# A change to a kernel

A Trainium2 kernel in Tile. Each change is traced through the code before it is run; then its result is given, and at the end why.

## The inputs

From the reference program:

~~~python
D_MODEL = 1024
BATCH = 1
SEQ = 512
DEPTH = 2
GRID_W = 64
CTX_LEN = 256
RET_HEADS = 4
RET_QK_DIM = 64
RET_V_DIM = 128
RET_CHUNK = 128
ATT_HEADS = 4
ATT_KV_HEADS = 2
ATT_HEAD_DIM = 128
ATT_BLOCK = 128
ROPE_THETA = 10000.0
POOL_WINDOWS = (2, 4, 8, 16)
POOL_GROUP_DIM = 128
N_BRANCH = 3
BRANCH_WIDTH = 512
FFN_DIM = 3584
N_EXPERTS = 8
TOP_K = 2
NORM_EPS = 1e-6
GN_EPS = 1e-5
RET_QK_WIDTH = RET_HEADS * RET_QK_DIM
RET_WIDTH = RET_HEADS * RET_V_DIM
ATT_Q_WIDTH = ATT_HEADS * ATT_HEAD_DIM
ATT_KV_WIDTH = ATT_KV_HEADS * ATT_HEAD_DIM
POOL_WIDTH = len(POOL_WINDOWS) * POOL_GROUP_DIM
IN_SPLITS = (RET_QK_WIDTH, RET_QK_WIDTH, RET_WIDTH, RET_WIDTH, ATT_Q_WIDTH, ATT_KV_WIDTH, ATT_KV_WIDTH, POOL_WIDTH, N_BRANCH * D_MODEL)
IN_WIDTH = sum(IN_SPLITS)
kernel_name = 'hybrid_retention_gqa_pool_moe_dit'
~~~

The reference program's inputs, by name, type and shape:

~~~text
x: float32 [1, 512, 1024]
c: float32 [1, 1024]
ctx: float32 [1, 256, 1024]
c_ctx: float32 [1024]
w_ada: float32 [2, 1024, 6144]
b_ada: float32 [2, 6144]
norm_mix: float32 [2, 1024]
norm_ffn: float32 [2, 1024]
w_in: float32 [2, 1024, 6144]
ret_decay: float32 [2, 2, 4]
ret_gn: float32 [2, 512]
attn_qn: float32 [2, 128]
attn_kn: float32 [2, 128]
pool_w: float32 [2, 4, 128, 128]
pool_scale: float32 [2, 512]
w_branch: float32 [2, 3, 512, 1024]
w_out: float32 [2, 1024, 1024]
ffn_w1: float32 [1, 1024, 3584]
ffn_w3: float32 [1, 1024, 3584]
ffn_w2: float32 [1, 3584, 1024]
moe_router: float32 [1, 1024, 8]
moe_router_b: float32 [1, 8]
moe_w1: float32 [1, 8, 1024, 3584]
moe_w3: float32 [1, 8, 1024, 3584]
moe_w2: float32 [1, 8, 3584, 1024]
final_norm: float32 [1024]
~~~

## The kernel

This version passes the check below. Parts that the changes do not touch are left out, as marked.

~~~python
import math
from contextlib import ExitStack
import numpy as np
import concourse.bass as bass
import concourse.tile as tile
from concourse import mybir
from concourse.bass import ds
from concourse._compat import with_exitstack
F32 = mybir.dt.float32
F32R = mybir.dt.float32r
BF = mybir.dt.bfloat16
I32 = mybir.dt.int32
# ... lines 13 to 16 left out
PSUM = bass.MemoryType.PSUM
DRAM = bass.MemoryType.DRAM
D = 1024
L = 512
C = 256
T0 = L + C
KT = D // 128
# ... lines 24 to 31 left out
class Stream:
    def __init__(self, tc, raws, raw_bufs):
        self.nc, self.raws, self.raw_bufs = tc.nc, raws, raw_bufs
        self.items, self.halves, self.tiles = [], [], {}
# ... lines 36 to 50 left out
    def pump(self, need=0):
        nc = self.nc
        top = min(max(self.n_used + self.ahead, self.n_used + need), self.limit, len(self.halves))
        while True:
            done = self.halves[self.n_split][0] if self.n_split < len(self.halves) else len(self.items)
            while self.n_dma < min(done + self.raw_bufs, len(self.items)):
                src = self.items[self.n_dma]
                t = self.raws[self.n_dma % len(self.raws)].tile([128, 2048], F32, name="raw")
# ... lines 59 to 65 left out
            if use is not None:
# ... lines 67 to 71 left out
            hi = self.pool.tile([128, 1024], F32R, name="wh")
# ... lines 73 to 94 left out
):
    nc = tc.nc
    V, A, PE, G, SY = nc.vector, nc.scalar, nc.tensor, nc.gpsimd, nc.sync
    consts = ctx.enter_context(tc.tile_pool(name="consts", bufs=1, reuse_waits="tile"))
    rawp = ctx.enter_context(tc.tile_pool(name="rawp", bufs=2, reuse_waits="tile"))
    small = ctx.enter_context(tc.tile_pool(name="small", bufs=2, reuse_waits="tile"))
    vp = ctx.enter_context(tc.tile_pool(name="vecs", bufs=1, reuse_waits="tile"))
    dram = ctx.enter_context(tc.tile_pool(name="dram", bufs=1, space=DRAM, reuse_waits="tile"))
    def dump(name, ap):
        if dbg is not None and name in dbg:
            SY.dma_start(dbg[name], ap)
    ws = Stream(tc, [rawp], 2)
    def kview(w, a):
        return w.rearrange("(k p) m -> p k m", p=128)
    def add_cols(w, c0):
        ws.add(kview(w, 8)[:, :, c0:c0 + 256], V_COL)
    def ada_src(li, j, h):
        return kview(w_ada[li], 8)[:, 4 * h:4 * h + 4, 512 * j:512 * j + 512]
    def ada_sum(li, j, nv):
        acc = {}
        def use(h):
            def fn(raw):
                if h == 0:
                    acc["t"] = st["adap"].tile([128, 2, 512], F32, name="acc")
                w = raw.rearrange("p (k m) -> p k m", k=4)
                for kk in range(4):
                    for s in range(nv):
                        t, sk = acc["t"][:, s], scol[:, 8 * s + 4 * h + kk:8 * s + 4 * h + kk + 1]
                        if h == 0 and kk == 0:
                            V.tensor_scalar(t, w[:, kk], sk, None, op0=OP.mult)
                        else:
                            V.scalar_tensor_tensor(t, w[:, kk], sk, t, op0=OP.mult, op1=OP.add)
                return acc["t"]
            return fn
        return use
    def add_ada(li, j):
        nv = 2 if li == 0 or j < 4 else 1
        use = ada_sum(li, j, nv)
        for h in range(2):
            ws.add_use(ada_src(li, j, h), use(h))
        return nv
    WT = {}
    for nm, c0, n in (("rq", 0, 2), ("rk", 2, 2), ("rv", 4, 4), ("rg", 8, 4), ("aq", 12, 4),
                      ("ak", 16, 2), ("av", 18, 2), ("u", 20, 4), ("g", 24, 24)):
        for j in range(n):
            WT[f"{nm}{j}"] = c0 + j
    assert len(WT) == 48
    ident = consts.tile([128, 128], F32, name="ident")
    lc0 = ExitStack()
    lcp = lc0.enter_context(tc.tile_pool(name="lcp", bufs=1, reuse_waits="tile"))
    diff = lcp.tile([128, 896], F32, name="diff")
    G.iota(diff, pattern=[[1, 896]], base=-384, channel_multiplier=-1, allow_small_or_imprecise_dtypes=True)
    V.tensor_scalar(ident, diff[:, 384:512], 0.0, None, op0=OP.is_equal)
    idp1 = lcp.tile([128, 128], F32, name="idp1")
    V.tensor_scalar(idp1, ident, 1.0, None, op0=OP.add)
    ones1 = consts.tile([128, 1], F32, name="ones1")
    V.memset(ones1, 1.0)
    magic = 0x5F3759DF
    def rsqrt(out_ap, v, n, make=None):
        def tl(nm, dt):
            return make() if make else small.tile([128, n], dt, name=f"rs_{nm}{n}")
        s = tl("s", I32).bitcast(I32)
        V.tensor_scalar(s, v.bitcast(I32), 1, None, op0=OP.logical_shift_right)
        s2 = s if make else tl("t", I32)
        V.tensor_scalar(s2, s, -1, magic, op0=OP.mult, op1=OP.add)
        vh = v if make else tl("v", F32)
        V.tensor_scalar(vh, v, -0.5, None, op0=OP.mult)
        r = s2.bitcast(F32)
        if make:
            a = make()
        for it in range(3):
            if not make:
                a = tl("a", F32)
            V.tensor_mul(a, r, r)
            V.tensor_mul(a, a, vh)
            r1 = out_ap if it == 2 else r if make else tl("r", F32)
            V.scalar_tensor_tensor(r1, a, 1.5, r, op0=OP.add, op1=OP.mult)
            r = r1
    def split(hi, lo, src):
        A.activation(hi, src, AF.Copy)
        V.tensor_sub(lo, src, hi)
    units = {}
    def unit(ph, nh, fn, tag=None):
        units.setdefault(ph, []).append((nh, fn, tag))
    st = {}
    later = []
    def hook():
        if later:
            later.pop(0)()
    def nothing():
        pass
    ready = set()
    mod = [vp.tile([128, 2, 48], F32, name=f"mod{li}") for li in range(2)]
    vec = [vp.tile([128, R_N], F32, name=f"vec{li}") for li in range(2)]
# ... lines 189 to 193 left out
    g2b = vp.tile([128, D], F32, name="g2b")
    def modulation(li, which, norm_row, k0=0, k1=KT):
# ... lines 196 to 200 left out
    def ada_direct(j, raws, mid=None):
        p = st["mm"].tile([128, 512], F32, name="mm")
        for k in range(KT):
            w = raws[k // 4].rearrange("p (k m) -> p k m", k=4)[:, k % 4]
# ... lines 205 to 207 left out
        r = st["sp"].tile([2, 512], F32, name="adarow")
# ... lines 209 to 213 left out
    def ada_store(li, j, nv, p):
        V.tensor_tensor(mod[li][:, :nv, 4 * j:4 * j + 4], p,
                        vec[li][:, None, R_BADA + 4 * j:R_BADA + 4 * j + 4].to_broadcast([128, nv, 4]), op=OP.add)
    def ada_sum_unit(li, j, nv):
        def fn(hs):
            acc = hs[1]
            if li == 1 and j >= 10:
                p = st["mm"].tile([128, 512], F32, name="mm")
                PE.matmul(p, ones1.to_broadcast([128, 128]), acc[:, 0], start=True, stop=True)
                g = g2b[:, 512 * (j - 10):512 * (j - 9)]
                V.tensor_add(g, g, p)
                return
            p = st["mm"].tile([128, 512], F32, name="mm")
            for s in range(nv):
                for q in range(4):
                    PE.matmul(p[:, 4 * s + q:4 * s + q + 1], acc[:, s, 128 * q:128 * q + 128], ones1, start=True, stop=True)
            ada_store(li, j, nv, p[:, :4 * nv].rearrange("p (s q) -> p s q", q=4))
        return fn
    class Mixer:
        def __init__(self, li):
            self.li, self.T = li, (T0 if li == 0 else L)
            self.tiles = [0, 1, 2, 3] + ([4, 5] if li == 0 else [])
            self.chunks = [(0, L)] + ([(L, T0)] if li == 0 else [])
            self.raw = {}
        def proj(self, name, both):
            li = self.li
            def fn(hs):
                (wh, wl), = hs
                chunks = [(0, L), (L, T0)] if both or li == 0 else [(0, L)]
# ... lines 243 to 257 left out
        def evac(self, name, c0, c1, p, first, last):
            mt, li = st["mt"], self.li
            kind = name.rstrip("0123456789")
            if kind == "g":
# ... lines 262 to 265 left out
                if last:
                    G.dma_start(st["gsp", li][int(name[1:])], t)
                return
            if kind == "u":
                if first:
                    n = 16 + L + (16 + C if li == 0 else 0)
                    self.raw[name] = mt([128, n], F32, "ubuf")
                    G.memset(self.raw[name], 0.0)
# ... lines 274 to 310 left out
        def stat(self, sq, tiles, scale, eps, name):
# ... lines 312 to 314 left out
            for j, t in enumerate(tiles):
                PE.matmul(p[:, 0, j:j + 1], sq[:, 128 * t:128 * t + 128], ones1, start=True, stop=True)
# ... lines 317 to 331 left out
        def retention(self):
            li, T, mt = self.li, self.T, st["mt"]
            for pr in range(2):
# ... lines 335 to 341 left out
                for h in (2 * pr, 2 * pr + 1):
                    yield from self.wait(f"rv{h}", f"rg{h}")
                    r0 = 64 * (h % 2)
                    rows = slice(r0, r0 + 64)
                    p = self.to_tokens(self.raw.pop(f"rv{h}"), 6)
# ... lines 347 to 375 left out
                    def scores(kts, q0, q1):
                        p = st["s2"].tile([128, 2, 512], F32, name="s2")
                        n = q1 - q0
                        for j, kt in enumerate(kts):
# ... lines 380 to 384 left out
                        for j, kt in enumerate(kts):
# ... lines 386 to 397 left out
                    def values(po, kts, s, n, first, last):
                        for j, kt in enumerate(kts):
# ... lines 400 to 404 left out
                    for i, kts in enumerate(pairs):
# ... lines 406 to 428 left out
                    G.dma_start(st["ysp", li][0][h], y[:, :T])
                    yield
            load_y(li, self, 0)
        def attention(self):
# ... lines 433 to 435 left out
            for kv in range(2):
# ... lines 437 to 452 left out
                for h in (2 * kv, 2 * kv + 1):
# ... lines 454 to 490 left out
                    def weigh(ph, pl, t0):
                        kts = range(6) if t0 < 4 else range(4, 6)
                        p = st["s2"].tile([128, 2, 512], F32, name="s2")
                        for i, kt in enumerate(kts):
# ... lines 495 to 501 left out
                    for t in todo:
# ... lines 503 to 505 left out
                        if prev is not None:
                            if (t - 1) % 2 == 0:
                                pt = [[mt([128, 2, 256], F32R, n) for _ in range(3)] for n in ("pth", "ptl")]
# ... lines 509 to 516 left out
                    G.dma_start(st["ysp", li][1][h], y[:, :T])
                    yield
        def pooling(self):
            li, T, mt = self.li, self.T, st["mt"]
            for g, w in enumerate(WINS):
# ... lines 522 to 554 left out
                for j, (c0, c1) in enumerate(self.chunks):
# ... lines 556 to 560 left out
                G.dma_start(st["ysp", li][2][g], y[:, :T])
# ... lines 562 to 564 left out
    def load_y(li, m, b):
        st["yr"] = st["my"].tile([128, 4, m.T], F32, name="yr")
        G.dma_start(st["yr"], st["ysp", li][b].rearrange("h p t -> p h t"))
    def merge_units(li, m):
# ... lines 569 to 571 left out
        for b in range(3):
            for mq in range(2):
                ws.add(w_branch[li, b].rearrange("(k p) m -> p k m", p=128)[:, :, 512 * mq:512 * mq + 512], V_BR)
                for hf in range(2):
                    def fn(hs, b=b, mq=mq, hf=hf):
                        (wh, wl), = hs
                        mg = st["mg"]
                        if mq == 0 and hf == 0:
                            st["yh"] = [mg.tile([128, T], F32R, name="yh", bufs=5) for _ in range(4)]
                            st["yl"] = [mg.tile([128, T], F32R, name="yl", bufs=5) for _ in range(4)]
# ... lines 582 to 586 left out
                        for q in range(2):
# ... lines 588 to 590 left out
                            for c0, c1 in chunks:
# ... lines 592 to 601 left out
                                else:
                                    V.scalar_tensor_tensor(gt[:, c0:c1], gt[:, c0:c1], 1.0, pv, op0=OP.add, op1=OP.mult)
                                    (G if b == 1 else V).tensor_add(mixed[:, mt, c0:c1], mixed[:, mt, c0:c1], gt[:, c0:c1])
# ... lines 605 to 608 left out
    def out_units(li, m):
        ph = f"out{li}"
        parts = [(0, L, 0), (L, T0, 1)] if li == 0 else [(0, L // 2, 0), (L // 2, L, 0)]
        kept = {}
        def part(mt, i):
            c0, c1, s = parts[i]
# ... lines 615 to 633 left out
        def rest(hs):
# ... lines 635 to 638 left out
        unit(ph, 0, rest)
# ... lines 640 to 654 left out
    def norm_stat():
        n = L // 128
        p = st["mm"].tile([128, 512], F32, name="mm")
        for j in range(n):
            PE.matmul(p[:, j:j + 1], st["ssq"][:, 128 * j:128 * j + 128], ones1, start=True, stop=True)
        v = small.tile([128, n], F32, name=f"var{n}")
        V.tensor_scalar(v, p[:, :n], 1.0 / D, EPS, op0=OP.mult, op1=OP.add)
# ... lines 662 to 673 left out
    def norm_ctx():
        p = st["mm"].tile([128, 512], F32, name="mm")
        PE.matmul(p[:, :C], ones1.to_broadcast([128, 128]), st["ssq"][:, L:T0], start=True, stop=True)
        v = wide()
        V.tensor_scalar(v, p[:, :C], 1.0 / D, EPS, op0=OP.mult, op1=OP.add)
# ... lines 679 to 694 left out
    def ffn_units():
# ... lines 696 to 717 left out
        def down(g, hs):
            last = g == FT // GF - 1
            parts = [(0, 0, L), (1, L, T0)]
            jobs = [(mt, p) for p in parts for mt in range(KT)] if last else [(mt, p) for mt in range(KT) for p in parts]
            for mt, (s, c0, c1) in jobs:
# ... lines 723 to 733 left out
                if last:
                    square_in(mt, c0, c1)
                    hook()
                    if mt == KT - 1:
                        if s == 0:
                            ws.pump()
                        st["done"](s)
        def add_down(g):
            for j in range(GF // 2):
                r0 = (GF * g + 2 * j) * 128
                ws.add(ffn_w2[0, r0:r0 + 256].rearrange("(k p) m -> p k m", p=128), V_ROW)
            unit("ffn", GF, lambda hs: down(g, hs), "down")
        w1v, w3v = ffn_w1[0].rearrange("(k p) m -> p k m", p=128), ffn_w3[0].rearrange("(k p) m -> p k m", p=128)
        for f in range(0, FT, 2):
            ws.pair(w1v[:, :, 128 * f:128 * f + 256], w3v[:, :, 128 * f:128 * f + 256])
# ... lines 749 to 756 left out
    BOTH = ("rk", "rv", "ak", "av")
    order = ["u0 u2 rq0 rk0 rv0 rg0 g0 g2 g4 ada4 rv2 rg2 g6 ada5 g8 ada6 ak0 av0 aq0 g10 ada7 g12 ada8 g14 aq2 "
             "ada9 g16 ada10 g18 ada11 g20 g22",
             "u0 u2 rq0 rk0 rv0 rg0 g0 g2 g4 rv2 rg2 g6 g8 ak0 av0 aq0 g10 g12 g14 aq2 g16 g18 g20 g22"]
    limits = {}
    def plan_layer(li):
# ... lines 763 to 773 left out
        limits[f"mix{li}"] = len(ws.halves)
        merge_units(li, m)
        limits[f"merge{li}"] = len(ws.halves)
        out_units(li, m)
        limits[f"out{li}"] = len(ws.halves)
    plan_layer(0)
    ffn_units()
    limits["ffn"] = len(ws.halves)
    plan_layer(1)
    NCH = F // 512
    def add_w2(e, ch):
        for h in range(2):
            r0 = 512 * ch + 256 * h
            ws.add(moe_w2[0, e, r0:r0 + 256].rearrange("(k p) m -> p k m", p=128), V_ROW)
    todo = [(e, ch) for e in range(NE) for ch in range(NCH)]
    for i, (e, ch) in enumerate(todo):
        for w in (moe_w1, moe_w3):
            v = w[0, e].rearrange("(k p) m -> p k m", p=128)
            for h in range(2):
                ws.add(v[:, 4 * h:4 * h + 4, 512 * ch:512 * ch + 512], V_K4)
# ... lines 794 to 796 left out
    limits["moe"] = len(ws.halves)
    def run(ph, gen=None):
        def tick():
            if gen is not None:
                next(gen, None)
        st["tick"] = tick
        for nh, fn, tag in units[ph]:
            tick()
            fn(ws.take(nh))
            ws.pump()
        if gen is not None:
            for _ in gen:
                pass
    st["xsp"] = dram.tile([128, KT, T0], F32, name="xsp0")
    st["hS"] = dram.tile([L, D], F32, name="hS")
    st["acc"] = dram.tile([L + 128, D], F32, name="acc")
    st["lg"] = vp.tile([128, 4, NE], F32, name="lg")
    for li in range(2):
        T = T0 if li == 0 else L
        st["gsp", li] = [dram.tile([128, T], F32, name=f"gsp{li}_{j}") for j in range(24)]
        st["ysp", li] = [dram.tile([4, 128, T], F32, name=f"ysp{li}_{b}") for b in range(3)]
    rope_t = lcp.tile([128, 4, 512], F32, name="rope_t")
    st["rope_r"] = (rope_t[:, 0], rope_t[:, 1])
    st["rope_a"] = (rope_t[:, 2], rope_t[:, 3])
    ptab = lcp.tile([128, 4, 2, 8], F32, name="ptab")
    st["ptab"] = ptab
    hp0 = ExitStack()
    hpool = hp0.enter_context(tc.tile_pool(name="hpool", bufs=1, reuse_waits="tile"))
    st["hh"] = hpool.tile([128, KT, T0], F32R, name="hh")
    st["hl"] = hpool.tile([128, KT, T0], F32R, name="hl")
    wp0 = ExitStack()
    wpool = wp0.enter_context(tc.tile_pool(name="wpool", bufs=4, reuse_waits="tile"))
    st["wpool"] = wpool
    st["adap"] = wp0.enter_context(tc.tile_pool(name="adap", bufs=2, reuse_waits="tile"))
    ws.stage(wpool, 3, limits["mix0"])
    with tc.tile_pool(name="start", bufs=1, reuse_waits="tile") as sp, tc.tile_pool(name="start_ps", bufs=8, space=PSUM, reuse_waits="tile") as mm:
        st["mm"], st["sp"] = mm, sp
        xtok = sp.tile([128, 6, D], F32, name="xtok")
        crow = sp.tile([16, 128], F32, name="crow")
        A.dma_start(crow[0:8], c.rearrange("o (k p) -> (o k) p", p=128))
        A.dma_start(crow[8:16], c_ctx.rearrange("(k p) -> k p", p=128))
        raws = {}
        def load_x(t):
            SY.dma_start(xtok[:, t], x[0, 128 * t:128 * t + 128] if t < 4 else ctxt[0, 128 * t - L:128 * t - L + 128])
        def load_ada(j, h):
            r = rawp.tile([128, 2048], F32, name="raw") if (j, h) == (3, 0) else sp.tile([128, 2048], F32, name="araw", bufs=3)
            SY.dma_start(r.rearrange("p (k m) -> p k m", k=4), ada_src(0, j, h))
            raws[j, h] = r
        for t, a in ((0, (0, 0)), (1, (0, 1)), (2, (2, 0)), (3, None), (4, None), (5, (2, 1))):
            load_x(t)
            if a:
                load_ada(*a)
        vrow = sp.tile([R_N, 2, 128], F32, name="vrow")
# ... lines 850 to 852 left out
        rdb = sp.tile([128, 16], F32, name="rdb")
# ... lines 854 to 856 left out
        th = sp.tile([128, 16], F32, name="cth")
        A.activation(th, p[:, :16], AF.Tanh, scale=0.5)
        V.scalar_tensor_tensor(scol, th, 1.0, p[:, :16], op0=OP.add, op1=OP.mult)
        V.tensor_scalar(scol, scol, 0.5, None, op0=OP.mult)
        ss = sp.tile([128, 6], F32, name="ss")
        xT = sp.tile([128, KT, T0], F32, name="xT0")
        def turn(t):
            junk = sp.tile([128, D], F32, name="junk")
            A.activation(junk, xtok[:, t], AF.Square, accum_out=ss[:, t:t + 1])
# ... lines 866 to 877 left out
        for li in range(2):
# ... lines 879 to 881 left out
        ada_direct(0, [raws[0, h] for h in range(2)])
        use = ada_sum(0, 2, 2)
        use(0)(raws[2, 0])
        for t in range(1, 6):
            turn(t)
        vv = sp.tile([128, 6], F32, name="vv")
        V.tensor_scalar(vv, ss, 1.0 / D, EPS, op0=OP.mult, op1=OP.add)
        rr = sp.tile([128, 6], F32, name="rr")
        rsqrt(rr, vv, 6)
        acc2 = use(1)(raws[2, 1])
# ... lines 892 to 895 left out
        def spread_rr():
# ... lines 897 to 901 left out
            for k in range(KT):
                for s, (c0, c1) in enumerate(((0, L), (L, T0))):
                    V.tensor_mul(u[:, k, c0:c1], xT[:, k, c0:c1], rb[s])
        ada_direct(1, [raws[1, h] for h in range(2)], spread_rr)
        ada_sum_unit(0, 2, 2)([None, acc2])
        modulation(0, 0, R_NMIX, 0, 4)
        ws.pump()
# ... lines 909 to 911 left out
        A.dma_start(g2b, bass.AP(tensor=b_ada.tensor, offset=b_ada[1, 5 * D:6 * D].offset, ap=[[0, 128], [1, D]]))
        A.activation(lg2, rdb, AF.Exp)
        V.tensor_scalar(lgc, lg2, -1.0, None, op0=OP.mult)
        def norm0(k):
            for s, (c0, c1) in enumerate(((0, L), (L, T0))):
# ... lines 917 to 925 left out
        ada_direct(3, [raws[3, h] for h in range(2)])
# ... lines 927 to 929 left out
    def router_setup():
# ... lines 931 to 937 left out
        for w in range(2):
# ... lines 939 to 941 left out
            r = nrm.tile([128, D], F32, name=f"abrow{w}")
# ... lines 943 to 952 left out
        G.iota(jp, pattern=[[1, 128]], base=0, channel_multiplier=-1, allow_small_or_imprecise_dtypes=True)
        V.tensor_scalar(upper, jp, 0.0, None, op0=OP.is_gt)
        V.memset(onesb, 1.0)
        G.iota(e8, pattern=[[1, NE]], base=0, channel_multiplier=0, allow_small_or_imprecise_dtypes=True)
        G.iota(slot, pattern=[[1, SL]], base=1, channel_multiplier=0, allow_small_or_imprecise_dtypes=True)
        G.iota(tp[:, 0:1], pattern=[[1, 1]], base=0, channel_multiplier=1, allow_small_or_imprecise_dtypes=True)
# ... lines 959 to 964 left out
        zero = nrm.tile([128, D], F32, name="rowx", bufs=2)
        V.memset(zero, 0.0)
        A.dma_start(st["acc"][L:], zero)
    CAP, OVF = 128, 64
    SL = CAP + OVF
    upper = vp.tile([128, 128], BF, name="upper")
    onesb = vp.tile([128, 128], BF, name="onesb")
    e8 = vp.tile([128, NE], F32, name="e8")
    slot = vp.tile([128, SL], F32, name="slot")
    tp = vp.tile([128, 2], F32, name="tp")
    tok = vp.tile([128, 4, 4], BF, name="tok")
    top = vp.tile([128, 4, 8], F32, name="top")
    idx = vp.tile([128, 4, 8], U32, name="idx")
    def router_half(i):
# ... lines 979 to 984 left out
        for j in range(2):
# ... lines 986 to 989 left out
            junk = nrm.tile([128, D], F32, name="rowh", bufs=2)
            A.activation(junk.rearrange("p (a b) -> p a b", a=2), p, AF.Square, accum_out=ss[:, j:j + 1])
# ... lines 992 to 995 left out
        V.tensor_scalar(v, ss, 1.0 / D, EPS, op0=OP.mult, op1=OP.add)
        r = small.tile([128, 2], F32, name="rrs")
        rsqrt(r, v, 2)
        hs = [nrm.tile([128, D], F32, name="rowh", bufs=2) for _ in range(2)]
# ... lines 1000 to 1004 left out
            V.max(top[:, t], lg[:, t])
            V.max_index(idx[:, t], top[:, t], lg[:, t])
        for j in range(2):
            t = 2 * i + j
            V.scalar_tensor_tensor(hs[j], hs[j], r[:, j:j + 1], st["abrow"][1], op0=OP.mult, op1=OP.add)
            SY.dma_start(st["hS"][128 * t:128 * t + 128], hs[j])
            x_ = nrm.tile([128, D], F32, name="rowx", bufs=2)
            A.activation(x_.rearrange("p (a b) -> p a b", a=2), ps[j], AF.Copy)
            SY.dma_start(st["acc"][128 * t:128 * t + 128], x_)
    def moe():
        es = ExitStack()
# ... lines 1016 to 1022 stand in the diff
        def bank(tag):
            return pa.tile([128, 512], F32, name=tag)
        def banks(tag):
            return pa.tile([128, 2, 512], F32, name=tag)
        hS, acc, lg = st["hS"], st["acc"], st["lg"]
        idf = mo.tile([128, 4, 2], F32, name="idf")
        V.tensor_copy(idf, idx[:, :, 0:2])
        sel = mo.tile([128, 2, 4, NE], F32, name="sel")
        for j in range(2):
            V.tensor_tensor(sel[:, j], idf[:, :, j:j + 1].to_broadcast([128, 4, NE]), e8[:, None, :].to_broadcast([128, 4, NE]), op=OP.is_equal)
        selb = mo.tile([128, 4, NE], BF, name="selb")
        V.tensor_add(selb, sel[:, 0], sel[:, 1])
# ... lines 1035 to 1051 left out
        wts = mo.tile([128, 4, NE, 4], BF, name="wts")
        def weights():
            wt = mo.tile([128, 4, 2], F32, name="wt")
            ex = mo.tile([128, 4], F32, name="ex")
            V.tensor_sub(ex, top[:, :, 1], top[:, :, 0])
            A.activation(ex, ex, AF.Exp)
            V.tensor_scalar(wt[:, :, 0], ex, 1.0, None, op0=OP.add)
            V.reciprocal(wt[:, :, 0], wt[:, :, 0])
            V.tensor_mul(wt[:, :, 1], ex, wt[:, :, 0])
# ... lines 1061 to 1070 left out
        mx = ew.enter_context(tc.tile_pool(name="moex", bufs=1, side="right", reuse_waits="tile"))
        def slots_a(posv, slotv, n):
            oh = mx.tile([128, 4, SL], BF, name="oh")
# ... lines 1074 to 1076 left out
        def slots_b(oh, n, rows, wv=None):
            p = bank("tr")
            parts = [(0, min(n, 128))] + ([(128, n)] if n > 128 else [])
            res = []
            for i, (s0, s1) in enumerate(parts):
# ... lines 1082 to 1085 left out
            if wv is not None:
                weigh_slots(p, 4, oh, wv, parts)
            for i, (s0, s1) in enumerate(parts):
                m = s1 - s0
                ii = mx.tile([128, 2], I32, name=f"sli{i}", bufs=2)
# ... lines 1091 to 1093 left out
            for i, (m, ii) in enumerate(res):
                f = mx.tile([128, 2], F32, name=f"slf{i}", bufs=2)
# ... lines 1096 to 1098 left out
            return res if wv is None else (res, take_weights(p, 4, parts))
        def weigh_slots(p, c, oh, wv, parts):
            for i, (s0, s1) in enumerate(parts):
                for t in range(4):
                    PE.matmul(p[:s1 - s0, c + 4 * i:c + 4 * i + 4], oh[:, t, s0:s1], wv(t), start=(t == 0), stop=(t == 3))
        def take_weights(p, c, parts):
            got = []
            for i, (s0, s1) in enumerate(parts):
                m = s1 - s0
                w = mx.tile([128, 2], F32, name=f"slw{i}", bufs=2)
                V.tensor_copy(w[:m, 0:1], p[:m, c + 4 * i:c + 4 * i + 1])
                V.tensor_add(w[:m, 0:1], w[:m, 0:1], p[:m, c + 4 * i + 1:c + 4 * i + 2])
                V.tensor_add(w[:m, 1:2], w[:m, 0:1], p[:m, c + 4 * i + 2:c + 4 * i + 3])
                got.append(w[:, 1:2])
            return got
        def gather(res):
            out_ = []
            for i, (m, ii) in enumerate(res):
                g = mx.tile([128, D], F32, name=f"gat{i}", bufs=1)
                G.indirect_dma_start(out=g[:m], out_offset=None, in_=hS,
                                     in_offset=bass.IndirectOffsetOnAxis(ap=ii[:m, 0:1], axis=0))
                out_.append(g)
            return out_
        def turn_rows(g, m, hi, lo, qs=None):
            w = 4 if m == 128 else 8
            for q in range(KT // w) if qs is None else qs:
                p = bank("tr")
                pv = p[:, :w * m].rearrange("p (k m) -> p k m", k=w)
                for k in range(w):
                    kk = w * q + k
                    PE.transpose(pv[:, k], g[:m, 128 * kk:128 * kk + 128], ident[:m, :m])
                split(hi[:, w * q:w * q + w], lo[:, w * q:w * q + w], pv)
        def scatter(y, m, ii):
            G.indirect_dma_start(out=acc, out_offset=bass.IndirectOffsetOnAxis(ap=ii[:m, 1:2], axis=0),
# ... lines 1133 to 1153 left out
        class Expert:
            def __init__(self, e):
                self.e = e
            def prep(self, i):
# ... lines 1158 to 1166 left out
                elif i == 2:
                    self.xh = mx.tile([128, KT, 128], F32R, name="xh", bufs=2)
                    self.xl = mx.tile([128, KT, 128], F32R, name="xl", bufs=2)
                    turn_rows(self.rows[0], 128, self.xh, self.xl, [0])
                elif i == 3:
                    turn_rows(self.rows[0], 128, self.xh, self.xl, [1])
                else:
                    if e == 0:
                        p, parts = bank("tr"), [(0, 128), (128, SL)]
                        weigh_slots(p, 0, self.oh, lambda t: wts[:, t, e], parts)
                        self.w = take_weights(p, 0, parts)
                    self.xo = mx.tile([128, KT, 128], F32R, name="xo", bufs=1)
                    turn_rows(self.rows[1], OVF, self.xo[:, :, :OVF], self.xo[:, :, OVF:])
        experts = [Expert(e) for e in range(NE)]
        halved = {}
        def fold(p, n):
            t = mx.tile([OVF, 512], F32, name="fold", bufs=1)
            A.activation(t[:, :n], p[OVF:, :n], AF.Copy)
            V.tensor_add(t[:, :n], t[:, :n], p[:OVF, :n])
            return t
        def up2(W, xo, tag):
            p = bank(tag)
            n = 0
            for k in range(KT):
                for w in W[k // 2]:
                    PE.matmul(p, xo[:, k], w[:, k % 2], start=(n == 0), stop=(n == 2 * KT - 1))
                    n += 1
            return p
        def down2(y2, W, go, first, last):
            for j in range(4):
                for n in range(2):
                    for i, w in enumerate(W[j]):
                        PE.matmul(y2[:, n], go[:, j], w[:, 0, 512 * n:512 * n + 512], start=first and j == 0 and i == 0,
                                  stop=last and j == 3 and i == 1)
        def weigh(yo, y, f):
            V.scalar_tensor_tensor(yo, y, f, g2b, op0=OP.mult, op1=OP.mult)
        def finish(ex):
            (m, ii), f = ex.slots[0], ex.w[0]
            yo = mx.tile([128, D], F32, name="yo", bufs=1)
            weigh(yo, ex.y.rearrange("p a b -> p (a b)"), f)
            scatter(yo, 128, ii)
        def finish2(ex):
            (m, ii), f = ex.slots[1], ex.w[1]
            yo = mx.tile([OVF, D], F32, name="yo", bufs=1)
            for n in range(2):
                t = fold(ex.y2[:, n], 512)
                s = slice(512 * n, 512 * n + 512)
                V.scalar_tensor_tensor(yo[:, s], t, f[:m], g2b[:m, s], op0=OP.mult, op1=OP.mult)
            scatter(yo, m, ii)
        for i in range(5):
            experts[0].prep(i)
            if i == 1:
                weights()
                ws.pump()
        def turn_ovf(g2):
            go = mx.tile([128, 4, 128], F32R, name="go", bufs=1)
            turn_g(g2, OVF, go[:, :, :OVF], go[:, :, OVF:])
            return go
        prev = None
        es.enter_context(tc.manual_schedule())
        def down_prev(go):
            ex, ch, g, g2, count = prev
            W2 = ws.take(4)
            ws.pump()
            if ch == 0:
                ex.y, ex.y2 = banks("y"), banks("y2")
            if go is None:
                with tc.If(count > CAP):
                    go = turn_ovf(g2)
            down3(ex.y, W2, gh, gl, ch == 0, ch == NCH - 1)
            if ch == NCH - 1:
                finish(ex)
            with tc.If(count > CAP):
                down2(ex.y2, W2, go, ch == 0, ch == NCH - 1)
                if ch == NCH - 1:
                    finish2(ex)
            ws.pump()
        for e in range(NE):
            ex = experts[e]
            nxt = experts[e + 1] if e + 1 < NE else None
            count = nc.values_load(cnti[0:1, e:e + 1], min_val=0, max_val=L)
            for ch in range(NCH):
                W1 = ws.take(4)
                ws.pump()
                if nxt and ch == 1:
                    nxt.prep(0)
                a = bank("a")
                up3(a, W1, ex.xh, ex.xl)
                if prev:
                    gh = mx.tile([128, 4, 128], F32R, name="gth", bufs=1)
                    gl = mx.tile([128, 4, 128], F32R, name="gtl", bufs=1)
                    turn_g(prev[2], 128, gh, gl)
                g = mx.tile([128, 512], F32, name="g", bufs=2)
                A.activation(g, a, AF.Silu)
                W3 = ws.take(4)
                ws.pump()
                b = bank("b")
                up3(b, W3, ex.xh, ex.xl)
                V.tensor_mul(g, g, b)
                if nxt and ch in (2, 4, 5):
                    nxt.prep({2: 1, 4: 2, 5: 3}[ch])
                g2 = mx.tile([OVF, 512], F32, name="g2", bufs=2)
                go = None
                with tc.If(count > CAP):
                    t = fold(up2(W1, ex.xo, "z"), 512)
                    A.activation(g2, t, AF.Silu)
                    if ch:
                        go = turn_ovf(prev[3])
                    t = fold(up2(W3, ex.xo, "a"), 512)
                    V.tensor_mul(g2, g2, t)
                ws.pump()
                if prev:
                    down_prev(go)
                prev = (ex, ch, g, g2, count)
                if nxt and ch == NCH - 1:
                    nxt.prep(4)
        gh = mx.tile([128, 4, 128], F32R, name="gth", bufs=1)
        gl = mx.tile([128, 4, 128], F32R, name="gtl", bufs=1)
        turn_g(prev[2], 128, gh, gl)
        down_prev(None)
        most = nc.values_load(cnti[0:1, NE:NE + 1], min_val=0, max_val=L)
        with tc.If(most > SL):
            with tc.For_i(0, NE, 1) as ei:
                ce = nc.values_load(cnti[0:1, ds(ei, 1)], min_val=0, max_val=L)
                pe_t = mx.tile([128, 4], F32, name="pe_t")
                V.tensor_copy(pe_t, pos[:, :, ds(ei, 1)].rearrange("p t o -> p (t o)"))
                au_t = mx.tile([128, 4, 4], BF, name="au_t")
                V.tensor_copy(au_t, wts[:, :, ds(ei, 1), :].rearrange("p t o c -> p t (o c)"))
                for base in range(SL, L, 128):
                    with tc.If(ce > base):
                        sl2 = mx.tile([128, 128], F32, name="sl2")
# ... lines 1298 to 1301 left out
                        xh = mx.tile([128, KT, 128], F32R, name="xh", bufs=2)
                        xl = mx.tile([128, KT, 128], F32R, name="xl", bufs=2)
                        turn_rows(rows[0], 128, xh, xl)
                        y = banks("y")
                        for ch in range(NCH):
                            ps = []
                            for w, tag in ((moe_w1, "a"), (moe_w3, "b")):
                                W = []
                                for h in range(4):
                                    r = rawp.tile([128, 2048], F32, name="raw")
                                    src = w[0, ds(ei, 1), 256 * h:256 * h + 256, 512 * ch:512 * ch + 512]
                                    SY.dma_start(r[:, :1024].rearrange("p (k m) -> p k m", k=2),
                                                 src.rearrange("o (k p) m -> p (o k) m", p=128))
                                    wh = wm.tile([128, 1024], F32R, name="wh")
                                    wl = wm.tile([128, 1024], F32R, name="wl")
                                    split(wh, wl, r[:, :1024])
                                    W.append((wh.rearrange("p (k m) -> p k m", k=2), wl.rearrange("p (k m) -> p k m", k=2)))
                                p = bank(tag)
                                up3(p, W, xh, xl)
                                ps.append(p)
                            g = mx.tile([128, 512], F32, name="g", bufs=2)
                            A.activation(g, ps[0], AF.Silu)
                            V.tensor_mul(g, g, ps[1])
                            gh = mx.tile([128, 4, 128], F32R, name="gth", bufs=1)
                            gl = mx.tile([128, 4, 128], F32R, name="gtl", bufs=1)
                            turn_g(g, 128, gh, gl)
                            W = []
                            for j in range(4):
                                r = rawp.tile([128, 2048], F32, name="raw")
                                src = moe_w2[0, ds(ei, 1), 512 * ch + 128 * j:512 * ch + 128 * j + 128]
                                SY.dma_start(r[:, :1024], src.rearrange("o p m -> p (o m)"))
                                wh = wm.tile([128, 1024], F32R, name="wh")
                                wl = wm.tile([128, 1024], F32R, name="wl")
                                split(wh, wl, r[:, :1024])
                                W.append((wh.rearrange("p (k m) -> p k m", k=1), wl.rearrange("p (k m) -> p k m", k=1)))
                            down3(y, W, gh, gl, ch == 0, ch == NCH - 1)
                        (m, ii), f = res[0], sw[0]
                        yo = mx.tile([128, D], F32, name="yo", bufs=1)
                        weigh(yo, y.rearrange("p a b -> p (a b)"), f)
                        scatter(yo, 128, ii)
        ew.close()
        fin = es.enter_context(tc.tile_pool(name="fin", bufs=1, side="right", reuse_waits="tile"))
        fnb = fin.tile([128, D], F32, name="fnb")
        A.dma_start(fnb, bass.AP(tensor=final_norm.tensor, offset=final_norm.offset, ap=[[0, 128], [1, D]]))
        ssf = fin.tile([128, 4], F32, name="ssf")
        vf = fin.tile([128, 4], F32, name="vf")
        rf = fin.tile([128, 4], F32, name="rf")
        xs = [fin.tile([128, D], F32, name="xt", bufs=4) for _ in range(4)]
        for t in range(4):
            SY.dma_start(xs[t], acc[128 * t:128 * t + 128])
        for h in (slice(0, 2), slice(2, 4)):
            for t in range(h.start, h.stop):
                junk = fin.tile([128, D], F32, name="fj", bufs=2)
                A.activation(junk, xs[t], AF.Square, accum_out=ssf[:, t:t + 1])
            V.tensor_scalar(vf[:, h], ssf[:, h], 1.0 / D, EPS, op0=OP.mult, op1=OP.add)
# ... lines 1357 to 1361 left out
    def mix_phase(li):
        m = mixers[li]
        T = m.T
        with tc.tile_pool(name="mix_mm", bufs=3, space=PSUM, reuse_waits="tile") as mm, tc.tile_pool(name="mix_s2", bufs=2, space=PSUM) as s2, \
                tc.tile_pool(name="mix_po", bufs=1, space=PSUM, reuse_waits="tile") as po:
            st["mm"], st["s2"], st["po"] = mm, s2, po
            n3, n2 = (14, 8) if li == 0 else (8, 13)
            my = ExitStack()
            st["my"] = my.enter_context(tc.tile_pool(name="my", bufs=1, side="right", reuse_waits="tile"))
            with tc.tile_pool(name="mx", bufs=1, side="right", reuse_waits="tile") as mx:
                def mt(shape, dt, name):
                    by = 4 * int(np.prod(shape[1:]))
                    if by <= 64:
                        return small.tile(shape, dt, name=name, bufs=2)
                    if by <= 2048:
                        return mx.tile(shape, dt, name=name, tag="t2", bufs=n2)
                    n = by // 4
                    t = mx.tile([128, n], dt, name=name, tag="t3", bufs=n3, padded_shape=[128, 896])
                    return t if len(shape) == 2 else t.rearrange("p (a b) -> p a b", a=shape[1])
                st["mt"] = mt
                ws.stage(st["wpool"], 3, limits[f"mix{li}"])
                def seq():
                    yield from m.pooling()
                    yield from m.retention()
                    yield from m.attention()
                run(f"mix{li}", seq())
            with tc.tile_pool(name="mg", bufs=1, side="right", reuse_waits="tile") as mg:
                st["mg"] = mg
                st["mixed"] = mg.tile([128, KT, T], F32, name="mixed")
                ws.stage(st["wpool"], 3 + li, limits[f"merge{li}"] + 3 + li)
                run(f"merge{li}")
                for b in range(3):
                    dump(f"y{b}_{li}", st["ysp", li][b])
            my.close()
            if li == 0:
                st["xrc"] = xc = ExitStack()
                st["xc"] = xc.enter_context(tc.tile_pool(name="xc", bufs=1, side="right", reuse_waits="tile")).tile([128, KT, C], F32, name="xc")
                SY.dma_start(st["xc"], st["xsp"][:, :, L:])
                st["nrm"] = xc.enter_context(tc.tile_pool(name="nrm0", bufs=1, side="right", reuse_waits="tile"))
# ... lines 1401 to 1404 left out
            st["xl"] = xr.enter_context(tc.tile_pool(name=f"xl{li}", bufs=1, side="right", reuse_waits="tile")).tile([128, KT, L], F32, name="xl")
            SY.dma_start(st["xl"], st["xsp"][:, :, :L])
            if li:
                st["nrm"] = xr.enter_context(tc.tile_pool(name="nrm1", bufs=1, side="right", reuse_waits="tile"))
            with tc.tile_pool(name="wo", bufs=5 - li, side="right", reuse_waits="tile") as wo:
                ws.stage(wo, 5, limits[f"out{li}"])
                if li == 0:
                    modulation(0, 1, R_NFFN)
                    st["done"] = lambda i: norm_part(i, *((1, 1), (0, 0))[i])
                else:
                    later.extend([nothing] * 3 + [router_setup])
                    st["done"] = lambda i: later.extend([nothing, lambda: router_half(0)]) if i == 0 else router_half(1)
                run(f"out{li}")
    def open_left(*pools):
        es = ExitStack()
        return es, [es.enter_context(tc.tile_pool(name=n, bufs=b, reuse_waits="tile")) for n, b in pools]
    mix_phase(0)
    dump("x1l", st["xl"])
    wp0.close()
    wp0, (st["wpool"],) = open_left(("wpool_f", 5))
    ad0, (st["adap"],) = open_left(("adap_f", 2))
    with tc.tile_pool(name="ffn_mm", bufs=8, space=PSUM, reuse_waits="tile") as mm:
        st["mm"] = mm
        ws.stage(st["wpool"], 3, limits["mix1"])
        with tc.tile_pool(name="fp", bufs=1, side="right", reuse_waits="tile") as fp:
            st["fp"] = fp
            def done(s):
                if s == 0:
                    modulation(1, 0, R_NMIX)
                norm_part(s, *((1, 2), (1, 0))[s])
            st["done"] = done
            run("ffn")
        dump("x2l", st["xl"])
        st["xsp"] = dram.tile([128, KT, L], F32, name="xsp1")
        G.dma_start(st["xsp"], xv(slice(0, KT), 0, L))
# ... lines 1440 to 1446 left out
    if dbg is not None and "stop" in dbg:
# ... lines 1448 to 1453 left out
def tables():
# ... lines 1455 to 1468 left out
    for g, w in enumerate(WINS):
# ... lines 1470 to 1475 left out
def kernel(**inputs):
# ... lines 1477 to 1484 left out
    args.append(nc.dram_tensor("out_0_dram", (1, L, D), F32, kind="ExternalOutput").ap())
# ... lines 1486 to 1489 left out
~~~

## The check

Each version is built for the chip and then run in the instruction-level simulator with its race detector on. The run must end, and the outputs must be finite and agree with the reference within bounds. A version can fail by a data race, a semaphore race, a deadlock, NaN or inf, wrong values, a read of memory that it has not written, or a refusal by the build. The simulator fills memory that was never written with NaN and refuses most reads of bytes that still belong to an earlier tile. Tile gives a tile its slot at its first write; tiles of one tag take their slots in the order in which the code first writes them, while other ready work may be reordered; a deadlock over slots is found when the kernel is built. The race detector takes semaphore waits and drains, with what follows from them, as order. Queue order serves between TensorE's matmuls and transposes, except in the row-tile case below; on another engine it does not order a compute instruction's write after an earlier compute instruction's read, whatever the distance. It also counts as data races, when nothing orders them, two engines on one PSUM bank and 32-partition quadrant, reads included; two matmuls from different row tiles of one tiling mode into one bank and quadrant; and two Pool instructions in which different Q7 cores both read or both write the same 16 partitions, the cores being counted from each operand's start partition. A wait on an engine's compute instruction covers its earlier compute instructions. Most reads of SBUF or PSUM bytes last written under another tensor's name are refused, padding included.

## Change 1, to the kernel above

~~~diff
--- before.py
+++ after.py
@@ -1016,7 +1016,7 @@
         mo = es.enter_context(tc.tile_pool(name="mo", bufs=1, reuse_waits="tile"))
         ew = ExitStack()
         rawp2 = ew.enter_context(tc.tile_pool(name="rawp2", bufs=3, reuse_waits="tile"))
-        wm = ew.enter_context(tc.tile_pool(name="wm", bufs=13, reuse_waits="tile"))
+        wm = ew.enter_context(tc.tile_pool(name="wm", bufs=12, reuse_waits="tile"))
         pa = es.enter_context(tc.tile_pool(name="pa", bufs=1, space=PSUM, reuse_waits="tile"))
         ws.raws, ws.raw_bufs = [rawp, rawp2, rawp, rawp2, rawp2], 5
         ws.stage(wm, 5, limits["moe"])
~~~

### Trace

1. The diff has one hunk. `bufs` of the SBUF pool `wm` goes from 13 to 12. It touches the tags `"wh"` and `"wl"`, each `[128, 1024]` F32R. `ws.stage(wm, 5, limits["moe"])` is unchanged. No PSUM bank, shape, index or instruction changes.

2. Space. One tile is 1024 × 4 = 4096 bytes per partition. With two tags, 13 slots take 106,496 bytes and 12 take 98,304. The pool shrinks by 8 KiB, so the build cannot refuse it for space.

3. Writers and readers. `pump` allocates `hi = self.pool.tile([128, 1024], F32R, name="wh")` for each half. The `wl` allocation is in the lines left out; the fallback loop prints the pair as `wh`/`wl`. Slot reuse is guarded by waits that Tile generates, so a slot fewer adds waits and removes none. The open question is whether a split needs a slot whose release lies behind it.

4. Look-ahead. `top = min(max(self.n_used + self.ahead, self.n_used + need), self.limit, len(self.halves))`. The body of `stage` is left out; its second argument, 5, matches `ahead` by the calls printed. So after each `take(4)` and `ws.pump()`, halves up to `n_used + 5` have been split.

5. Stream order. Lines 794 to 796, which place `add_w2`, are left out. The order of the takes fixes it: W1, W3, then the W2 of the previous chunk in `down_prev`. Counted from 0, half number n is write n + 1 of its tag and needs at most 11 earlier tiles still unreleased.

6. First trip (e=0, ch=0), numbering halves from 0. `W1 = ws.take(4)` gives 0-3 and the pump splits up to 8, which makes 9 tiles. `up3(a, W1, ...)` reads 0-3. `W3 = ws.take(4)` gives 4-7, `n_used` is 8, and the pump splits 9 to 12. Half 12 is the thirteenth tile of the tag. This count matches the constant: 4 + 4 + 5 = 13.

7. Can half 12 get a slot among 12? It needs one of 0-11 released. Halves 0-3 have a second reader: `t = fold(up2(W1, ex.xo, "z"), 512)` inside `with tc.If(count > CAP):`. Halves 4-7 are read by `up3(b, W3, ...)` and again by `up2(W3, ex.xo, "a")` in the same block. Halves 8-11 are the next trip's W1, taken after the block. None of the twelve is released before that If block ends.

8. Where does the split of half 12 stand? It is traced by the `ws.pump()` directly after `W3 = ws.take(4)`, before the If. `es.enter_context(tc.manual_schedule())` precedes the loop, and by its name it fixes the traced order on each engine. `split` writes `hi` on ScalarE and `lo` on VectorE; the stream's own split lines are partly left out. The If block holds ScalarE and VectorE work (`fold`, `A.activation(g2, t, AF.Silu)`, `V.tensor_mul(g2, g2, t)`) and is scheduled as one unit. The Trainium skill ("PSUM — Partial Sum Buffer") states that the ScalarE and VectorE queues are strict FIFO. The split waits for the block's end, and the block sits behind the split on the same queues. That is a cycle.

9. Could the split slide past the block? Nothing inside the block reads half 12, so a free scheduler could defer it until 0-3 are released. The manual schedule removes that freedom, as far as the printed line shows. This is the main doubt.

10. Middle trip (ch=1). W1 = 8-11 and the pump reaches 16. The If of trip 0 has released 0-7, so 9 tiles are live. W3 = 12-15 and the pump reaches 20: 8-20 are live, 13 again, with W1 held by the coming If. In `down_prev`, W2 = 16-19 and the pump reaches 24: 16-24, 9 tiles. The peak of 13 recurs on each trip.

11. Last trips. `self.limit` caps `top`. On the final chunk, W1 and W3 are followed by two W2 groups, so the peak is still 13 there. The closing `down_prev(None)` holds only 4.

12. Fallback loop under `tc.If(most > SL)`. Each `W` holds four `wh`/`wl` pairs that `up3` or `down3` reads directly afterwards. Twelve slots cover that need with room.

13. Weighing. Space, races and stale reads close in steps 2 and 3. The slot demand of 13 against 12 appears on the first trip and does not depend on the data, since the If is built whatever `count` is. A slot cycle is found when the kernel is built. The forecast is a deadlock at half 12, with a pass possible only if the split is deferred past the If block.

Verdict before the run: it deadlocks (chance of passing: 12 in 100).

### Result

The version deadlocked.

~~~text
DeadlockException: Deadlock detected!
Tile wh_17936 (needed by I-17938, InstActivation from kernel.py::75) is waiting for a slot of tag 'wh' (without tag= or offset=, a tile's tag is its name) of pool 'wm' (bufs=12); all of that tag's slots are held by wh_17788, wh_17792, wh_17798, wh_17802, wh_17808, wh_17873, wh_17879, wh_17883, wh_17889, wh_17920, wh_17926, wh_17930.
If the tiles on a line above must be live at the same time, raise bufs= for their tag or give some of them another tag.
  line 1486, in kernel: with tile.TileContext(nc) as tc:
~~~

## Trying a fix

Steps 6 to 8 found this fault. `wh_17936` is half 12; the twelve listed holders, `wh_17788` to `wh_17930`, are halves 0 to 11. `bufs=12` needs 4 + 4 + 4, so the likely look-ahead argument 5 must fall to 4.

~~~diff
--- before.py
+++ after.py
@@ -1020,5 +1020,5 @@
         pa = es.enter_context(tc.tile_pool(name="pa", bufs=1, space=PSUM, reuse_waits="tile"))
         ws.raws, ws.raw_bufs = [rawp, rawp2, rawp, rawp2, rawp2], 5
-        ws.stage(wm, 5, limits["moe"])
+        ws.stage(wm, 4, limits["moe"])
         def bank(tag):
             return pa.tile([128, 512], F32, name=tag)
~~~

After W3 the pump now stops at half 11, so 0 to 11 fill twelve slots. Half 12 is split after the If block, when 0 to 3 are released. Later trips also peak at 12. Each take needs four halves, and four are ready. The pool keeps 12 slots and no space is added. The risks are the left-out bodies of `stage` and `take`, and raw tiles refilled in a different order; the printed loop still bounds those. Chance of passing: 91 in 100.

The patched version passed the check.

The run confirms that a look-ahead of 4 fits twelve `wh` slots. It bears out the reading of the argument 5, a guess at the left-out `stage`. The patch cures the fault, keeps `bufs=12` and gives up one half of prefetch. Dropping the `ws.pump()` after `W3 = ws.take(4)`, since another follows the If block, is a second place, not run. The patched version was not run on a chip.

## Why change 1 failed

The rule comes from the message: tiles of one tag that must be live together need that many `bufs`. Halves split ahead count too when their split is traced before the last reader of the held ones and is not deferred past that reader. Before the change, `bufs=13` on `wm` protected these lines: it equalled the takes held for the If block plus the look-ahead.

On a chip. The build stops while the instructions are being ordered, so no program exists and nothing reaches a chip.

The trace in hindsight. The forecast was right. Steps 6 and 7 decided it, and the passing patched version, with one half less look-ahead, agrees with their count.

The result settles the doubt of step 9: the split was not deferred past the block, though the message does not say that `manual_schedule` is why. It also confirms the ScalarE writer of step 8.

Step 4 inferred `ahead` = 5 from the left-out `stage`; the holders' runs of five, four and three support it. Steps 5, 10 and 11, and the place of halves 8-11 in step 7, rest on the left-out placement of `add_w2`. With look-ahead 5, the later trips were never reached. The patched version built whole, so its later trips and the fallback loop of step 12 found their slots among 12; whether the check's data entered that loop is not shown.

To carry over. When `bufs` of a prefetched weight pool is lowered and the splits are not deferred past the readers, count the tiles held until their last reader, readers inside a later `tc.If` block included, and add the look-ahead traced before that block. The sum must fit the new `bufs`; if it does not, lower the look-ahead, or trace the splits ahead after the block that releases the held tiles.
